# A change to a kernel

A Trainium2 kernel in raw Bass. Each change is traced through the code before it is run; then its result is given, and at the end why.

## The inputs

From the reference program:

~~~python
D_MODEL = 1024
BATCH = 1
SEQ = 1024
DEPTH = 1
PLE_DIM = 256
ATTN_HEADS = 16
HEAD_DIM = 64
ATTN_WIDTH = ATTN_HEADS * HEAD_DIM
POOL_WINDOWS = (2, 4, 8, 16)
N_POOL_GROUPS = len(POOL_WINDOWS)
POOL_GROUP_DIM = 256
POOL_WIDTH = N_POOL_GROUPS * POOL_GROUP_DIM
MIX_WIDTH = ATTN_WIDTH + POOL_WIDTH
Q_BLOCK = 128
EPS = 1e-6
SPLIT_SIZES = (ATTN_WIDTH, ATTN_WIDTH, ATTN_WIDTH, ATTN_WIDTH, ATTN_HEADS, POOL_WIDTH, POOL_WIDTH)
IN_COLS = sum(SPLIT_SIZES)
SPLIT_POINTS = tuple(int(v) for v in np.cumsum(SPLIT_SIZES)[:-1])
kernel_name = "hymba_fox_pool_hybrid"
_drawn_inputs = setup_inputs
def setup_inputs(seed: int = 0) -> dict:
    key = jax.random.key(seed)
    ks = jax.random.split(key, 12)
    f32 = jnp.float32
    x = jax.random.normal(ks[0], (BATCH, SEQ, D_MODEL), f32)
    p = jax.random.normal(ks[1], (DEPTH, BATCH, SEQ, PLE_DIM), f32)
    norm_pre = 1.0 + 0.05 * jax.random.normal(ks[2], (DEPTH, D_MODEL), f32)
    norm_post = 1.0 + 0.05 * jax.random.normal(ks[3], (DEPTH, D_MODEL), f32)
    w_in = jax.random.normal(ks[4], (DEPTH, D_MODEL, IN_COLS), f32) * D_MODEL ** -0.5
    b_f = 3.0 + 0.5 * jax.random.normal(ks[5], (DEPTH, ATTN_HEADS), f32)
    w_pool = jax.random.normal(ks[6], (DEPTH, N_POOL_GROUPS, POOL_GROUP_DIM, POOL_GROUP_DIM), f32) * POOL_GROUP_DIM ** -0.5
    pool_scale = 1.0 + 0.1 * jax.random.normal(ks[7], (DEPTH, POOL_WIDTH), f32)
    w_out = jax.random.normal(ks[8], (DEPTH, MIX_WIDTH, D_MODEL), f32) * MIX_WIDTH ** -0.5
    w_pg = jax.random.normal(ks[9], (DEPTH, D_MODEL, D_MODEL), f32) * D_MODEL ** -0.5
    w_pe = jax.random.normal(ks[10], (DEPTH, PLE_DIM, D_MODEL), f32) * (0.5 * PLE_DIM ** -0.5)
    return {"x": x, "p": p, "norm_pre": norm_pre, "norm_post": norm_post,
            "w_in": w_in, "b_f": b_f, "w_pool": w_pool, "pool_scale": pool_scale,
            "w_out": w_out, "w_pg": w_pg, "w_pe": w_pe}
def setup_inputs(seed=0):
    import zlib
    import numpy as np
    out = dict(_drawn_inputs(seed))
    spreads = {}
    factors = {}
    for name, (base, spread) in spreads.items():
        noise = np.random.default_rng([zlib.crc32(name.encode()), seed]).standard_normal(out[name].shape)
        drawn = base * np.exp(spread * noise) if base else spread * noise
        out[name] = __import__('jax').numpy.asarray(drawn.astype(out[name].dtype))
    for name, factor in factors.items():
        out[name] = (out[name] * factor).astype(out[name].dtype)
    return out
~~~

## The kernel

This version passes the check below. Parts that the changes do not touch are left out, as marked.

~~~python
from contextlib import ExitStack
import concourse.bass as bass
from concourse import mybir
F32 = mybir.dt.float32
F32R = mybir.dt.float32r
BF16 = mybir.dt.bfloat16
ACT = mybir.ActivationFunctionType
ALU = mybir.AluOpType
P = 128
D = 1024
S = 1024
KB = D // P
TB = S // P
HALF = 512
HEADS = 16
DH = 64
PAIRS = HEADS // 2
WINDOWS = (2, 4, 8, 16)
GROUPS = len(WINDOWS)
PAD = max(WINDOWS)
PLE = 256
PB = PLE // P
EPS = 1e-6
SCALE = DH ** -0.5
MASKED = -1e30
COL_Q, COL_K, COL_V, COL_Z = 0, D, 2 * D, 3 * D
COL_F = 4 * D
COL_U = COL_F + HEADS
COL_ZP = COL_U + D
JOB_PAIR = GROUPS
JOB_OUT_POOL = JOB_PAIR + PAIRS
JOB_OUT_ATTN = JOB_OUT_POOL + KB // 4
JOB_PG = JOB_OUT_ATTN + KB // 4
def first_half(job):
    return 2 + 8 * job
TILES = 2 * TB
STEPS = TILES + 3
QUADS = {}
# ... lines 39 to 41 left out
NQUADS = 2 + len(QUADS)
PLAN = [2, 2, 2, 1, 1, 1, 2, 2, 2, 2, 1, 2, 1, 1, 2, 2, 2, 2, 2]
PLAN_LATE = [1, 2, 2, 2, 1, 1, 2, 2, 2, 2, 1, 2, 1, 1, 2, 2, 2, 2, 2]
for _plan in (PLAN, PLAN_LATE):
    assert len(_plan) == STEPS and sum(_plan) == 4 * 2 * (KB // 2)
def quad_first(n):
    return (n - 2, 1) in QUADS
def pieces(plan, n):
    at = sum(plan[:n])
    return [(i // 8, i // 4 % 2, 2 * (i % 4)) for i in range(at, at + plan[n])]
FIRST_UNITS = ((0, 0), (1, 0), (0, 1), (1, 1))
def mix_blocks(n):
    at = 4 * (n + 1)
    return [divmod(i, KB) for i in range(at, min(at + 4, 2 * KB))]
def quad_blocks(n, q):
    return range(4 * q, min(4 * q + 4, n % TB + 1))
def hymba_kernel(nc, x, p, norm_pre, norm_post, w_in, b_f, w_pool, pool_scale, w_out, w_pg, w_pe, ramp, out):
    with ExitStack() as ctx:
        def sem(name):
            return ctx.enter_context(nc.semaphore(name))
        def psum(name, shape):
            return ctx.enter_context(nc.psum_tensor(name, shape, F32))
# ... lines 64 to 66 left out
        def at(name, shape, dt, offset):
            n = 2 if dt == BF16 else 4
            for d in shape[1:]:
                n *= d
            n = (n + 31) // 32 * 32
            assert offset + n <= end, (name, offset + n, end)
            return nc.alloc_sbuf_tensor_at(name, shape, dt, offset=offset), offset + n
        def sb(name, shape, dt=F32):
            t, place[0] = at(name, shape, dt, place[0])
            return t
# ... lines 77 to 79 left out
        w_raw = sb("w_raw", [P, 2, KB, P])
        w_h = sb("w_h", [P, 2, KB, P], F32R)
        w_l = sb("w_l", [P, 2, KB, P], F32R)
        gate = sb("gate", [P, 2, S])
        vT = sb("vT", [P, S])
        ident = sb("ident", [P, P])
        ident_b = sb("ident_b", [P, P], BF16)
        mask_b = sb("mask_b", [P, P], BF16)
        ones = sb("ones", [P, P])
        gpost = sb("gpost", [P, KB])
        pscale = sb("pscale", [P, KB])
        ramp_sb = sb("ramp_sb", [P, GROUPS, PAD])
        bf_sb = sb("bf_sb", [HEADS, 1])
        ssq = sb("ssq", [P, TB])
        rms = sb("rms", [P, TB])
        rinv = sb("rinv", [P, TB])
        eps_sb = sb("eps_sb", [P, 1])
        wait_sb = sb("wait_sb", [P, 1])
        wait_act = sb("wait_act", [P, 1])
        wait_pool = sb("wait_pool", [P, 2])
        neg_max = sb("neg_max", [P, 3])
        den = sb("den", [P, 3])
        rden = sb("rden", [P, 3])
        pv_tmp = sb("pv_tmp", [P, 2, 2 * P])
        pe_raw = sb("pe_raw", [P, 2, PB, P])
        pe_h = sb("pe_h", [P, 2, PB, P], F32R)
        pe_l = sb("pe_l", [P, 2, PB, P], F32R)
        region = place[0]
        q_st, k_st = [], []
        for i in range(2):
            q_st.append(sb(f"q_st{i}", [P, 2, S], F32R))
            k_st.append(sb(f"k_st{i}", [P, 2, S], F32R))
        region2 = place[0]
        k_sw = sb("k_sw", [P, 2, S], F32R)
        pt_h = [sb("pt0_h", [P, 6, 2 * P], F32R), None]
# ... lines 115 to 139 left out
        mix_dram = nc.dram_tensor("mix_scratch", [2 * KB, P, S], F32).ap()
        c8_dram = nc.dram_tensor("c8_scratch", [HEADS, S], F32).ap()
# ... lines 142 to 150 left out
        raw_in = [sem("raw_in0"), sem("raw_in1")]
# ... lines 152 to 171 left out
        w_hi_done = sem("w_hi_done")
        w_lo_done = sem("w_lo_done")
        wp_hi = sem("wp_hi")
        wp_lo = sem("wp_lo")
        pj_ready = sem("pj_ready")
        pj_hi = sem("pj_hi")
        pj_free = sem("pj_free")
# ... lines 179 to 227 left out
        def f32(t):
            return t.bitcast(F32)
        def half(h):
            return slice(h * HALF, (h + 1) * HALF)
        def chunk_col(job, c, pool):
            if pool:
                return job * 256 + ((COL_U if c < 2 else COL_ZP) + P * (c % 2))
            return job * P + (COL_Z, COL_Q, COL_K, COL_V)[c]
        block = ctx.enter_context(nc.Block())
        @block.sync
        def _(sp):
            def load_w(slot, src, split):
                if split is not None:
                    sp.wait_ge(w_lo_done, split)
                sp.dma_start(w_raw[:, slot], src.rearrange("(k p) c -> p k c", p=P)).then_inc(raw_in[slot], 16)
            def load_in(job, c, pool):
                m = (job if pool else job + GROUPS) * 4 + (1 + c)
                split = m - 1 if pool else None if c == 1 else m if c == 0 else m - 1
                load_w((1 + c) % 2, w_in[0, :, bass.ds(chunk_col(job, c, pool), P)], split)
            def load_out(j):
                rows = slice(D, 2 * D) if j < KB else slice(0, D)
                load_w((1 + j) % 2, w_out[0, rows, (j % KB) * P:(j % KB + 1) * P], 4 * JOB_OUT_POOL + j)
            def load_pg(db, par):
                load_w((1 + par) % 2, w_pg[0, :, bass.ds(db * P, P)], db + 4 * JOB_PG)
# ... lines 252 to 263 left out
            def load_wp(g):
                sp.dma_start(wp_raw, w_pool[0, bass.ds(g, 1)].rearrange("g (c p) n -> p (g c) n", p=P)).then_inc(wp_in, 16)
            def store_pool(g):
                for dc in range(2):
                    sp.wait_ge(lin_gated, g * 4 + (2 * dc + 2))
                    sp.dma_start(mix_dram[bass.ds(g * 2 + (KB + dc), 1)].rearrange("a p s -> (a p) s"),
                                 gate[:, dc]).then_inc(gate_stored[dc], 16)
# ... lines 271 to 277 left out
            load_in(1, 1, True)
            def pool_loads(g, last):
                sp.wait_ge(wp_lo, g)
                load_wp(g)
                store_pool(g - 1)
                load_in(g, 2, True)
                load_in(g, 3, True)
                for c in range(2):
                    load_in(0 if last else g + 1, c, not last)
# ... lines 287 to 291 left out
            load_in(0, 3, False)
            def load_cb(pair, hd):
                sp.dma_start(cb[:, hd], c8_dram[bass.ds(pair * 2 + hd, 1), :].broadcast_to([P, S]))\
                  .then_inc(cb_in[hd], 16)
            sp.wait_ge(c8_stored, 16)
            sp.wait_ge(xs_done, TB)
# ... lines 298 to 301 left out
            load_in(1, 1, False)
            def pair_loads(pair, par, last):
                load_in(pair + 1, 2, False)
                load_in(pair + 1, 3, False)
# ... lines 306 to 314 left out
                if last:
                    sp.wait_ge(gate_stored[0], 16 * GROUPS)
                    sp.wait_ge(gate_stored[1], 16 * GROUPS)
                    for h in range(2):
                        sp.wait_ge(pj_ready, first_half(JOB_OUT_POOL) - 1 + h)
                        for y in range(KB):
                            sp.dma_start(hn_l_raw[:, y, half(h)], mix_dram[KB + y, :, half(h)]).then_inc(mix_in[h][y], 16)
# ... lines 322 to 337 left out
            def load_p(i):
                sp.dma_start(p_raw[:], p[0, 0, i * HALF:(i + 1) * HALF].rearrange("(b t) c -> t b c", t=P)).then_inc(p_in, 16)
            def load_pe(db, par):
                sp.dma_start(pe_raw[:, par], w_pe[0, :, bass.ds(db * P, P)].rearrange("(k p) c -> p k c", p=P))\
                  .then_inc(pe_in[par], 16)
# ... lines 343 to 346 left out
            for i in range(TB):
                sp.wait_ge(pj_ready, first_half(JOB_OUT_ATTN) + 2 * i)
                sp.dma_start(x_raw[:, i % 2], x[0, i * P:(i + 1) * P]).then_inc(xr_in[i % 2], 16)
                if i == 0:
# ... lines 351 to 358 left out
            def store_out(u, db, h, b):
                sp.wait_ge(ost_done, u + 1)
                sp.dma_start(out[0, half(h), bass.ds(db * P, P)].rearrange("(b t) c -> t b c", t=P),
                             gate[:, 1, half(b)].rearrange("p (b c) -> p b c", c=P)).then_inc(out_stored[b], 16)
            def gate_loads(db, par):
                load_pg(db + 2, par)
                sp.wait_ge(pe_lo, db + 1)
                load_pe(db + 2, par)
# ... lines 367 to 380 left out
        def _(pe):
            def three(bank, a_h, a_l, b_h, b_l, start, stop, done=None):
                pe.matmul(bank, a_h, b_h, start=start, stop=False)
                pe.matmul(bank, a_h, b_l, start=False, stop=False)
                last = pe.matmul(bank, a_l, b_h, start=False, stop=stop)
                if done is not None:
                    last.then_inc(done, 1)
            def project_f(h, k0, k1):
                for k in range(k0, k1):
                    three(pj[0:HEADS, h], w_h[:, 0, k, 0:HEADS], w_l[:, 0, k, 0:HEADS], hn_h[:, k, half(h)],
                          hn_l[:, k, half(h)], k == 0, k == KB - 1, pj_ready if k == KB - 1 else None)
            def project(slot, h, k0, k1, moving):
                m_h, m_l = moving
                for k in range(k0, k1):
                    three(pj[:, h], w_h[:, slot, k], w_l[:, slot, k], m_h[:, k, half(h)], m_l[:, k, half(h)],
                          k == 0, k == KB - 1, pj_ready if k == KB - 1 else None)
            def piece(job, c, h, k0, k1, moving=(hn_h, hn_l)):
                if k0 == 0:
                    if h == 0:
                        pe.wait_ge(w_lo_done, job * 4 + (c + 2))
                    pe.wait_ge(pj_free, job * 8 + (2 * c + h + 1))
                project((1 + c) % 2, h, k0, k1, moving)
            def transpose_quad(dst, blocks):
                for n, b in enumerate(blocks):
                    last = pe.transpose(dst[:, n, :], b, ident[:])
                return last
            pe.wait_ge(consts, 7)
            def turn_x(i):
                pe.wait_ge(xs_done, i + 1)
                for q in range(2):
                    r = 2 * i + q
                    if r >= 4:
                        pe.wait_ge(xt_lo, r - 3)
                    transpose_quad(ps_bank[:, r % 4].rearrange("p (b t) -> p b t", t=P),
                                   [x_all[:, i, (4 * q + b) * P:(4 * q + b + 1) * P] for b in range(4)])\
                        .then_inc(xt_ready, 1)
# ... lines 417 to 427 left out
            def linear(g):
                pe.wait_ge(pooled, g * 2 + 2)
                pe.wait_ge(wp_lo, g + 1)
                for dc in range(2):
                    for h in range(2):
                        for c in range(2):
                            three(ps_bank[:, 2 * dc + h], wp_h[:, c, dc * P:(dc + 1) * P], wp_l[:, c, dc * P:(dc + 1) * P],
                                  pooled_h[:, c, half(h)], pooled_l[:, c, half(h)], c == 0, c == 1, lin_ready if c else None)
            def job(j):
                for c in range(4):
                    for h in range(2):
                        piece(j, c, h, 0, KB)
# ... lines 440 to 462 left out
            def turn(pair, n, q):
                at_ = pair * NQUADS + QUADS[(n, q)]
                pe.wait_ge(p_ready, pair * TILES + (n + 1))
                pe.wait_ge(t_lo, at_)
                transpose_quad(pt, [e_sb[:, n % 3, b * P:(b + 1) * P] for b in quad_blocks(n, q)]).then_inc(t_ready, 1)
            def turn_v(pair, q):
                if q == 0:
                    pe.wait_ge(pj_free, pair * 8 + (2 + 8 * GROUPS + 8))
                else:
                    pe.wait_ge(t_lo, pair * NQUADS + q)
                transpose_quad(pt, [vT[:, b * P:(b + 1) * P] for b in range(4 * q, 4 * q + 4)]).then_inc(t_ready, 1)
            def values(pair, G):
                hd, g = divmod(G, TB // 2)
                last_quad = QUADS[(2 * G + 1, 1 if 2 * g + 1 >= 4 else 0)]
                pe.wait_ge(t_lo, pair * NQUADS + (last_quad + 1))
                if G >= 1:
                    pe.wait_ge(pv_added, pair * 8 + G)
                top = 2 * g + 1
                for b in range(top + 1):
                    c0 = P if b == top else 0
                    pe.matmul(pv[:, G % 2, c0:], v_s[:, b, hd], pt_h[G % 2][:, b, c0:], start=(b == 0), stop=False)
                    last = pe.matmul(pv[:, G % 2, c0:], v_s[:, b, hd], pt_l[G % 2][:, b, c0:], start=False, stop=(b == top))
                last.then_inc(pv_ready, 1)
            def attend(pair, par, plan, last=False):
                for n in range(STEPS):
                    fill = pieces(plan, n)
                    def filler():
                        if fill:
                            c, h, k0 = fill.pop(0)
                            if last and c == 0:
                                pe.wait_ge(mix_lo_even, h * (KB // 2) + k0 // 2 + 1)
                                pe.wait_ge(mix_lo_odd, h * (KB // 2) + k0 // 2 + 1)
                            piece(pair + (JOB_PAIR + 1), c, h, k0, k0 + 2)
                    if quad_first(n):
                        turn(pair, n - 2, 0)
                    if n < TILES:
                        if n == 0:
                            pe.wait_ge(pj_free, pair * 8 + (first_half(JOB_PAIR) + 6))
                        scores(pair, par, n)
                    if 3 <= n < TILES + 2 and not quad_first(n):
                        turn(pair, n - 2, 0)
                    filler()
                    if n == 0:
                        filler()
                    if n < 2:
                        turn_v(pair, n)
                    elif n == 2:
                        turn(pair, 0, 0)
                    elif quad_first(n):
                        turn(pair, n - 2, 1)
                    elif n == STEPS - 1:
                        values(pair, (n - 4) // 2)
                    while fill:
                        filler()
                    if n >= 4 and n % 2 == 0 and n < STEPS - 1:
                        values(pair, (n - 4) // 2)
# ... lines 519 to 526 left out
            def turn_again(a, c):
                pe.wait_ge(xr_in[c % 2], a * 32 + (c // 2 + 1) * 16)
                for q in range(2):
                    transpose_quad(ps_bank[:, 2 * (c % 2) + q].rearrange("p (b t) -> p b t", t=P),
                                   [x_raw[:, c % 2, (4 * q + b) * P:(4 * q + b + 1) * P] for b in range(4)])\
                        .then_inc(xr_t, 1)
                if c in (1, 2):
                    if c == 1:
                        pe.wait_ge(p_in, a * 16 + 16)
                    transpose_quad((pt[:], pv_bank)[c - 1], [p_raw[:, b, (c - 1) * P:c * P] for b in range(4)])\
                        .then_inc(p_t, 1)
            def sum_squares(h):
                pe.wait_ge(sq_summed, 2 * KB - 1 + h)
                for i in range(4 * h, 4 * h + 4):
                    last = pe.matmul(pj[:, h, i:i + 1], gate[:, 1, i * P:(i + 1) * P], ones[:, 0:1], start=True, stop=True)
                last.then_inc(ssum_ready, 1)
            def spread(h):
                pe.wait_ge(diag_done, h + 1)
                pe.matmul((pt[:], pv_bank)[h].rearrange("p b t -> p (b t)"), ones[:], gate[:, 0, half(h)], start=True, stop=True)\
                  .then_inc(rr_spread, 1)
# ... lines 547 to 563 left out
            piece(JOB_PG - 1, 3, 1, KB - 1, KB, attn)
            def embed(db, par, h, done=None):
                bank = ps_bank[:, 2 * par + h]
                if h == 0:
                    pe.wait_ge(pe_lo, db + 1)
                for k in range(PB):
                    three(bank, pe_h[:, par, k], pe_l[:, par, k], pT_h[:, k, half(h)], pT_l[:, k, half(h)],
                          k == 0, k == PB - 1, done if k == PB - 1 else None)
# ... lines 572 to 575 left out
            sum_squares(1)
            def gate_half(slot, h, b, first=False, done=None, k0=0, k1=KB):
                for k in range(k0, k1):
                    if first:
                        pe.wait_ge(h_lo, h * KB + k + 1)
                    three(pj[:, b], w_h[:, slot, k], w_l[:, slot, k], at_h[:, k, half(h)], at_l[:, k, half(h)],
                          k == 0, k == KB - 1, done if k == KB - 1 else None)
            def turn_out(u, b, first=False):
                pe.wait_ge(oT_done, u + 1)
                if not first:
                    pe.wait_ge(ost_done, u - 1)
                transpose_quad((pt[:], pv_bank)[b], [gate[:, 0, b * HALF + i * P:b * HALF + (i + 1) * P] for i in range(4)])\
                    .then_inc(oT_t, 1)
            for u, (db, h) in enumerate(FIRST_UNITS):
                if u < 2:
                    pe.wait_ge(w_lo_done, 4 * JOB_PG + 2 + db)
                else:
                    pe.wait_ge(sig_done, u - 1)
# ... lines 594 to 601 left out
            with pe.Fori(1, KB // 2) as a:
                for par in range(2):
                    for h in range(2):
                        u = a * 4 + (2 * par + h)
                        if h == 0:
                            pe.wait_ge(w_lo_done, a * 2 + (4 * JOB_PG + 2 + par))
                        pe.wait_ge(sig_done, u - 1)
                        gate_half((1 + par) % 2, h, h)
# ... lines 610 to 615 left out
        def _(act):
            def split_hi(slot, loads):
                act.wait_ge(raw_in[slot], loads * 16)
                act.activation(w_h[:, slot], w_raw[:, slot], ACT.Copy).then_inc(w_hi_done, 1)
            def split_next(job, c):
                act.wait_ge(pj_ready, job * 8 + (2 * c + 2))
                split_hi(c % 2, job * 2 + (c // 2 + 2))
            def x_quads(i):
                for q in range(2):
                    r = 2 * i + q
                    act.wait_ge(xt_ready, r + 1)
                    act.activation(hn_h[:, 4 * q:4 * q + 4, i * P:(i + 1) * P],
                                   ps_bank[:, r % 4].rearrange("p (b t) -> p b t", t=P), ACT.Copy).then_inc(xt_hi, 1)
            act.wait_ge(eps_set, 1)
            act.activation(wait_act[:], eps_sb[:], ACT.Sqrt)
            for i in range(TB):
# ... lines 632 to 637 left out
                if i == 4:
                    act.wait_ge(raw_in[0], 16)
                    act.activation(w_h[:, 0, :, 0:HEADS], w_raw[:, 0, :, 0:HEADS], ACT.Copy).then_inc(w_hi_done, 1)
            x_quads(TB - 2)
            x_quads(TB - 1)
            split_hi(1, 1)
            act.wait_ge(pj_free, 2)
            act.activation(gate[0:HEADS, 1], gate[0:HEADS, 0], ACT.Abs).then_inc(f_act, 1)
            act.wait_ge(f_act, 1)
            act.activation(gate[0:HEADS, 1], gate[0:HEADS, 1], ACT.Exp, scale=-1.0).then_inc(f_act, 1)
            act.wait_ge(f_act, 2)
            act.activation(gate[0:HEADS, 1], gate[0:HEADS, 1], ACT.Ln, bias=1.0).then_inc(f_act, 1)
            def z_half(job, c, h, dst):
                act.wait_ge(pj_ready, job * 8 + (3 + 2 * c + h))
                act.activation(dst, pj[:, h], ACT.Tanh, scale=0.5).then_inc(z_tanh, 1)
            def pool_job(g, first=False):
# ... lines 654 to 668 left out
            with act.Fori(1, GROUPS) as g:
                pool_job(g)
            def evacuate(pair, par, stored, c, h):
                if c == 0 and h == 0:
                    act.wait_ge(gate_stored[par], stored * 16)
                if c == 0:
                    z_half(pair + JOB_PAIR, c, h, gate[:, par, half(h)])
                elif c < 3:
                    act.wait_ge(pj_ready, pair * 8 + (first_half(JOB_PAIR) + 1 + 2 * c + h))
                    for hd in range(2):
                        rows = slice(DH * hd, DH * hd + DH)
                        act.activation((q_st, k_st)[c - 1][par][rows, hd, half(h)], pj[rows, h], ACT.Copy).then_inc(pj_hi, 1)
            for c in range(4):
                split_next(GROUPS, c)
                for h in range(2):
                    evacuate(0, 0, GROUPS, c, h)
            def quad_hi(pair, n, q):
                act.wait_ge(t_ready, pair * NQUADS + (QUADS[(n, q)] + 1))
                G = n // 2
                if G >= 2 and n % 2 == 0 and q == 0:
                    act.wait_ge(pv_ready, pair * 8 + (G - 1))
                bs = quad_blocks(n, q)
                act.activation(pt_h[G % 2][:, bs[0]:bs[-1] + 1, (n % 2) * P:(n % 2 + 1) * P], pt[:, 0:len(bs)], ACT.Copy)\
                   .then_inc(t_hi, 1)
            def v_hi(pair, q):
                act.wait_ge(t_ready, pair * NQUADS + (q + 1))
                act.activation(v_s[:, 4 * q:4 * q + 4, :, 0:DH], pt[:].rearrange("p b (h d) -> p b h d", h=2), ACT.Copy)\
                   .then_inc(t_hi, 1)
            def exps(pair, n):
                act.wait_ge(s_shifted, pair * TILES + (n + 1))
                e = e_sb[:, n % 3, 0:(n % TB + 1) * P]
                act.activation(e, e, ACT.Exp, bias=neg_max[:, n % 3:n % 3 + 1], scale=-1.0,
                               accum_out=den[:, n % 3:n % 3 + 1]).then_inc(e_done, 1)
            def v_copy(pair, G):
                hd = G // 4
                act.wait_ge(pv_ready, pair * 8 + (G + 1))
                if G >= 2:
                    act.wait_ge(attn_gated, pair * 8 + (G - 1))
                act.activation(pv_tmp[DH * hd:DH * hd + DH, G % 2], pv[DH * (1 - hd):DH * (1 - hd) + DH, G % 2], ACT.Copy)\
                   .then_inc(pv_copied, 1)
            def mix_high_pool(y, h):
                act.wait_ge(mix_in[h][y], 16)
                act.activation(hn_h[:, y, half(h)], hn_l_raw[:, y, half(h)], ACT.Copy).then_inc(mix_hi, 1)
            def mix_high_attn(y):
                if y == KB - 1:
                    act.wait_ge(attn_gated, 8 * PAIRS)
                    act.activation(at_h[:, y], gate[:, 1], ACT.Copy).then_inc(mix_hi, 1)
                else:
                    act.wait_ge(mix_in[0][y], 32)
                    act.activation(at_h[:, y], at_l_raw[:, y], ACT.Copy).then_inc(mix_hi, 1)
            def out_copy_pool(c, h, job):
                act.wait_ge(pj_ready, first_half(job) + 2 * c + h + 1)
                act.activation(mixed[:, 4 * (job - JOB_OUT_POOL) + c, half(h)], pj[:, h], ACT.Copy).then_inc(pj_free, 1)
            def attend(pair, nxt, par, stored, plan, last=False):
                def finished(n):
                    for c, h, k0 in pieces(plan, n) if n >= 0 else []:
                        if k0 == KB - 2:
                            if last:
                                out_copy_pool(c, h, JOB_OUT_POOL)
                            else:
                                evacuate(nxt, 1 - par, stored, c, h)
                for n in range(STEPS):
                    fill = pieces(plan, n)
                    if 3 <= n < TILES + 2:
                        quad_hi(pair, n - 2, 0)
                    if n >= 5 and n % 2:
                        v_copy(pair, (n - 5) // 2)
                    finished(n - 1)
                    if quad_first(n):
                        quad_hi(pair, n - 2, 1)
                    if n < TILES:
                        exps(pair, n)
                    if n < 2:
                        v_hi(pair, n)
                    elif n == 2:
                        quad_hi(pair, 0, 0)
                    for h, y in mix_blocks(n) if last else []:
                        mix_high_pool(y, h)
                    for c, h, k0 in fill:
                        if (h, k0) == (0, 0):
                            split_next(pair + (JOB_PAIR + 1), c)
                v_copy(pair, (STEPS - 5) // 2)
                finished(STEPS - 1)
            with act.Fori(0, 3) as a:
                attend(a * 2, a * 2 + 1, 0, a + GROUPS, PLAN)
                attend(a * 2 + 1, a * 2 + 2, 1, a + (GROUPS + 1), PLAN)
            attend(PAIRS - 2, PAIRS - 1, 0, 3 + GROUPS, PLAN)
            for h, y in mix_blocks(-1):
                mix_high_pool(y, h)
            attend(PAIRS - 1, None, 1, None, PLAN_LATE, True)
            for c in range(4):
                split_next(JOB_OUT_POOL + 1, c)
                for y in range(3 * c, min(3 * c + 3, KB)):
                    mix_high_attn(y)
                for h in range(2):
                    out_copy_pool(c, h, JOB_OUT_POOL + 1)
            def turned_again(a, c):
                for q in range(2):
                    act.wait_ge(xr_t, a * 8 + (2 * c + q + 1))
                    act.activation(xT[:, 4 * q:4 * q + 4, bass.ds(a * HALF + c * P, P)],
                                   ps_bank[:, 2 * (c % 2) + q].rearrange("p (b t) -> p b t", t=P), ACT.Copy)\
                       .then_inc(xr_done, 1)
                if c in (1, 2):
                    act.wait_ge(p_t, a * 2 + c)
                    act.activation(pT_h[:, c - 1, bass.ds(a * HALF, HALF)].rearrange("p (b t) -> p b t", t=P),
                                   (pt[:], pv_bank)[c - 1], ACT.Copy).then_inc(p_hi, 1)
            def split_pg(par, loads):
                split_hi((1 + par) % 2, loads)
            def pe_part(par, loads):
                act.wait_ge(pe_in[par], loads * 16)
                act.activation(pe_h[:, par], pe_raw[:, par], ACT.Copy).then_inc(pe_hi, 1)
# ... lines 780 to 785 left out
            def root(h):
                act.wait_ge(ssum_ready, h + 1)
                act.activation(rms[:, 4 * h:4 * h + 4], pj[:, h, 4 * h:4 * h + 4], ACT.Sqrt, bias=eps_sb[:], scale=1.0 / D)\
                   .then_inc(rr_done, 1)
            act.activation(wait_act[:], eps_sb[:], ACT.Sqrt)
            root(0)
            def h_high(n):
                h, k = divmod(n, KB)
                act.wait_ge(h_added, n + 1)
                act.activation(at_h[:, k, half(h)], mixed[:, k, half(h)], ACT.Copy).then_inc(h_hi, 1)
            def sigmoid(u, b, first=False):
                act.wait_ge(gp_ready, u + 1)
                if not first:
                    act.wait_ge(oT_t, u - 1)
                act.activation(gate[:, 0, half(b)], pj[:, b], ACT.Sigmoid).then_inc(sig_done, 1)
            def out_copy(u, b, first=False):
                act.wait_ge(oT_t, u + 1)
                if not first:
                    act.wait_ge(out_stored[b], u * 8 - 8 * b)
                act.activation(gate[:, 1, half(b)].rearrange("p (b c) -> p b c", c=P), (pt[:], pv_bank)[b], ACT.Copy)\
                   .then_inc(ost_done, 1)
            for n in range(2 * KB):
                if n == 1:
                    act.wait_ge(pj_ready, first_half(JOB_PG))
                    split_pg(1, 2 * JOB_PG + 2)
                if n == 5:
# ... lines 812 to 825 left out
            def gate_block(a, par, more):
                for h in range(2):
                    u = a * 4 + (2 * par + h)
                    sigmoid(u, h)
                    if h and more:
                        split_pg(par, a + (2 * JOB_PG + 2 + par))
                        pe_part(par, a + 2)
                    out_copy(u - 2, h)
# ... lines 834 to 841 left out
        def _(pool):
            pool.memset(ident[:], 0.0).then_inc(consts, 1)
            pool.memset(ident_b[:], 0.0).then_inc(consts, 1)
            pool.memset(mask_b[:], 0.0).then_inc(consts, 1)
            pool.memset(ones[:], 1.0).then_inc(consts, 1)
            pool.wait_ge(consts, 4)
            for t in (ident, ident_b):
# ... lines 849 to 852 left out
            def lo(slot, m):
                pool.wait_ge(w_hi_done, m + 1)
                pool.tensor_tensor(w_l[:, slot], w_raw[:, slot], f32(w_h[:, slot]), ALU.subtract).then_inc(w_lo_done, 1)
            pool.wait_ge(g_in, 16)
            for i in range(1, TB, 2):
                pool.wait_ge(x_in[i], 16)
                pool.tensor_tensor(xg[:, i // 2], x_all[:, i], g_pre, ALU.mult).then_inc(xg_done, 1)
                if i == 5:
                    pool.wait_ge(w_hi_done, 1)
                    f_cols = (slice(None), 0, slice(None), slice(0, HEADS))
                    pool.tensor_tensor(w_l[f_cols], w_raw[f_cols], f32(w_h[f_cols]), ALU.subtract).then_inc(w_lo_done, 1)
            lo(1, 1)
            def job_lo(j, c):
                lo(c % 2, j * 4 + (c + 2))
            def pool_job(g):
                job_lo(g, 0)
                pool.wait_ge(wp_hi, g + 1)
                pool.tensor_tensor(wp_l, wp_raw, f32(wp_h), ALU.subtract).then_inc(wp_lo, 1)
                for c in range(1, 4):
                    job_lo(g, c)
            with pool.Fori(0, GROUPS) as g:
                pool_job(g)
            def swap_k(par, hd):
                pool.dma_start(k_sw[DH:P, hd], k_st[par][0:DH, hd]).then_inc(ksw_in[hd], 16)
                pool.dma_start(k_sw[0:DH, hd], k_st[par][DH:P, hd]).then_inc(ksw_in[hd], 16)
            def pair_weights(pair, par):
                for c in range(4):
                    job_lo(pair + (JOB_PAIR + 1), c)
                pool.wait_ge(pj_free, pair * 8 + (first_half(JOB_PAIR + 1) + 6))
                pool.wait_ge(s_ready, pair * TILES + TB)
                pool.tensor_tensor(wait_pool[:, 0:1], ones[:, 0:1], ones[:, 0:1], ALU.subtract)
                swap_k(1 - par, 0)
                pool.wait_ge(s_ready, pair * TILES + TILES)
                pool.tensor_tensor(wait_pool[:, 1:2], ones[:, 0:1], ones[:, 0:1], ALU.subtract)
                swap_k(1 - par, 1)
            for c in range(4):
                job_lo(JOB_PAIR, c)
            pool.wait_ge(pj_free, first_half(JOB_PAIR) + 6)
            swap_k(0, 0)
            swap_k(0, 1)
            with pool.Fori(0, 3) as a:
                pair_weights(a * 2, 0)
                pair_weights(a * 2 + 1, 1)
            pair_weights(PAIRS - 2, 0)
            def mix_low_attn(y):
                pool.wait_ge(mix_hi, 2 * KB + y + 1)
                pool.tensor_tensor(at_l[:, y], at_l_raw[:, y], f32(at_h[:, y]), ALU.subtract).then_inc(mix_lo_even, 1)
            for h in range(2):
                for y in range(0, KB, 2):
                    pool.wait_ge(mix_hi, KB * h + y + 1)
                    pool.tensor_tensor(hn_l[:, y, half(h)], hn_l_raw[:, y, half(h)], f32(hn_h[:, y, half(h)]), ALU.subtract)\
                        .then_inc(mix_lo_even, 1)
            for c in range(4):
                job_lo(JOB_OUT_POOL, c)
            for c in range(4):
                job_lo(JOB_OUT_POOL + 1, c)
                for y in range(3 * c, min(3 * c + 3, KB)):
                    if y % 2 == 0:
                        mix_low_attn(y)
            def pe_low(par, db):
                pool.wait_ge(pe_hi, db + 1)
                pool.tensor_tensor(pe_l[:, par], pe_raw[:, par], f32(pe_h[:, par]), ALU.subtract).then_inc(pe_lo, 1)
            pe_low(0, 0)
            pe_low(1, 1)
            with pool.Fori(JOB_OUT_ATTN, JOB_PG) as j:
                for c in range(4):
                    job_lo(j, c)
            for n in range(2 * KB):
                h, k = divmod(n, KB)
# ... lines 922 to 930 left out
        def _(dve):
            def x_quads(i):
                for q in range(2):
                    r = 2 * i + q
                    dve.wait_ge(xt_hi, r + 1)
                    cols = slice(i * P, (i + 1) * P)
                    dve.tensor_tensor(hn_l[:, 4 * q:4 * q + 4, cols], ps_bank[:, r % 4].rearrange("p (b t) -> p b t", t=P),
                                      f32(hn_h[:, 4 * q:4 * q + 4, cols]), ALU.subtract).then_inc(xt_lo, 1)
            dve.memset(eps_sb[:], EPS).then_inc(eps_set, 1)
            for i in range(TB):
# ... lines 941 to 957 left out
            for h in range(2):
                dve.wait_ge(pj_ready, h + 1)
                if h == 0:
                    dve.wait_ge(ssq_done, TB)
                dve.tensor_scalar(gate[0:HEADS, 0, half(h)], pj[0:HEADS, h], bf_sb[:], -1.0, ALU.add, ALU.mult)\
                   .then_inc(pj_free, 1)
            dve.memset(e_sb[:, 1, 0:PAD], 0.0).then_inc(f_steps, 1)
            dve.wait_ge(f_act, 3)
# ... lines 966 to 973 left out
            def z_half(dst, h, index):
                dve.wait_ge(z_tanh, index + 1)
                dve.scalar_tensor_tensor(out=dst, in0=dst, scalar=1.0, in1=pj[:, h], op0=ALU.add, op1=ALU.mult)\
                   .then_inc(pj_free, 1)
            def gate_linear(g):
                dve.wait_ge(pj_free, 8 * g + 10)
                if g == 0:
                    dve.wait_ge(pscale_half, 1)
                for dc in range(2):
                    for h in range(2):
                        n = 4 * g + 2 * dc + h
                        dve.wait_ge(lin_ready, n + 1)
                        dve.scalar_tensor_tensor(out=gate[:, dc, half(h)], in0=ps_bank[:, 2 * dc + h],
                                                 scalar=pscale[:, 2 * g + dc:2 * g + dc + 1], in1=gate[:, dc, half(h)],
                                                 op0=ALU.mult, op1=ALU.mult).then_inc(lin_gated, 1)
            steps = [0]
            def then(ins):
                ins.then_inc(pool_steps, 1)
                steps[0] += 1
            def pool_window(g, c):
                w = WINDOWS[g]
                u, sums, win = e_sb[:, 0, 0:S], e_sb[:, 1], e_sb[:, 2, 0:S]
                dve.wait_ge(pj_free, 8 * g + 4 + 2 * c)
                if (g, c) == (0, 0):
                    dve.wait_ge(f_steps, 1)
                then(dve.tensor_tensor_scan(sums[:, PAD:], ones[:, 0:1].broadcast_to([P, S]), u, 0.0, ALU.mult, ALU.add))
                dve.wait_ge(pool_steps, steps[0])
                then(dve.tensor_tensor(win, sums[:, PAD:], sums[:, PAD - w:PAD - w + S], ALU.subtract))
                dve.wait_ge(pool_steps, steps[0])
                then(dve.tensor_tensor(win[:, 0:PAD], win[:, 0:PAD], ramp_sb[:, g], ALU.mult))
                dve.wait_ge(pool_steps, steps[0])
                then(dve.scalar_tensor_tensor(out=win, in0=win, scalar=1.0 / w, in1=u, op0=ALU.mult, op1=ALU.subtract))
                dve.wait_ge(pool_steps, steps[0])
                if g > 0:
                    dve.wait_ge(lin_ready, 4 * g)
                then(dve.tensor_copy(pooled_h[:, c], win))
                dve.wait_ge(pool_steps, steps[0])
                dve.tensor_tensor(pooled_l[:, c], win, f32(pooled_h[:, c]), ALU.subtract).then_inc(pooled, 1)
            for g in range(GROUPS):
                if g:
                    gate_linear(g - 1)
                for c in range(4):
                    for h in range(2):
                        if c < 2:
                            dve.wait_ge(pj_ready, 8 * g + 3 + 2 * c + h)
                            dve.tensor_copy(e_sb[:, 0, half(h)], pj[:, h]).then_inc(pj_free, 1)
                        else:
                            z_half(gate[:, c - 2, half(h)], h, 4 * g + 2 * (c - 2) + h)
                    if c < 2:
                        pool_window(g, c)
            gate_linear(GROUPS - 1)
            def evacuate(pair, par, c, h):
                if c == 0:
                    z_half(gate[:, par, half(h)], h, pair * 2 + (4 * GROUPS + h))
                elif c < 3:
                    st = (q_st, k_st)[c - 1][par]
                    for hd in range(2):
                        rows, other = slice(DH * hd, DH * hd + DH), slice(DH * (1 - hd), DH * (1 - hd) + DH)
                        dve.wait_ge(pj_hi, pair * 8 + (4 * c + 2 * h + hd - 3))
                        low = dve.tensor_tensor(st[other, hd, half(h)], pj[rows, h], f32(st[rows, hd, half(h)]), ALU.subtract)
                    low.then_inc(pj_free, 1)
                else:
                    dve.wait_ge(pj_ready, pair * 8 + (8 * GROUPS + 9 + h))
                    dve.tensor_copy(vT[:, half(h)], pj[:, h]).then_inc(pj_free, 1)
            dve.wait_ge(c8_stored, 16)
            for c in range(4):
                for h in range(2):
                    evacuate(0, 0, c, h)
            def wait_scores(pair, n):
                if n % TB == 0:
                    dve.wait_ge(cb_in[n // TB], pair * 16 + 16)
                dve.wait_ge(s_ready, pair * TILES + (n + 1))
                dve.memset(wait_sb[:], 0.0)
            def shift(pair, n):
                hd, w = n // TB, (n % TB + 1) * P
                dve.tensor_tensor_reduce(e_sb[:, n % 3, 0:w], ps[:, n % 2, 0:w], cb[:, hd, 0:w], -SCALE, 3e38,
                                         ALU.add, ALU.min, neg_max[:, n % 3:n % 3 + 1]).then_inc(s_shifted, 1)
            def normalise(pair, n):
                s = slice(n % 3, n % 3 + 1)
                e = e_sb[:, n % 3, 0:(n % TB + 1) * P]
                dve.wait_ge(e_done, pair * TILES + (n + 1))
                dve.reciprocal(rden[:, s], den[:, s]).then_inc(rden_done, 1)
                dve.wait_ge(rden_done, pair * TILES + (n + 1))
                dve.tensor_scalar(e, e, rden[:, s], 0.5, ALU.mult, ALU.mult).then_inc(p_ready, 1)
            def quad_lo(pair, n, q):
                G, bs = n // 2, quad_blocks(n, q)
                at_ = (slice(None), slice(bs[0], bs[-1] + 1), slice((n % 2) * P, (n % 2 + 1) * P))
                dve.wait_ge(t_hi, pair * NQUADS + (QUADS[(n, q)] + 1))
                dve.tensor_tensor(pt_l[G % 2][at_], pt[:, 0:len(bs)], f32(pt_h[G % 2][at_]), ALU.subtract)\
                   .then_inc(t_lo, 1)
            def v_lo(pair, q):
                dve.wait_ge(t_hi, pair * NQUADS + (q + 1))
                dve.tensor_tensor(v_s[:, 4 * q:4 * q + 4, :, DH:P], pt[:].rearrange("p b (h d) -> p b h d", h=2),
                                  f32(v_s[:, 4 * q:4 * q + 4, :, 0:DH]), ALU.subtract).then_inc(t_lo, 1)
            def add_and_gate(pair, par, G):
                hd = G // 4
                rows = slice(DH * hd, DH * hd + DH)
                cols = slice((G % 4) * 2 * P, (G % 4 + 1) * 2 * P)
                dve.wait_ge(pv_copied, pair * 8 + (G + 1))
                dve.tensor_tensor(pv_tmp[rows, G % 2], pv[rows, G % 2], pv_tmp[rows, G % 2], ALU.add).then_inc(pv_added, 1)
                dve.wait_ge(pv_added, pair * 8 + (G + 1))
                dve.tensor_tensor(gate[rows, par, cols], gate[rows, par, cols], pv_tmp[rows, G % 2], ALU.mult)\
                   .then_inc(attn_gated, 1)
            def mix_low_pool(y, h):
                dve.wait_ge(mix_hi, KB * h + y + 1)
                dve.tensor_tensor(hn_l[:, y, half(h)], hn_l_raw[:, y, half(h)], f32(hn_h[:, y, half(h)]), ALU.subtract)\
                   .then_inc(mix_lo_odd, 1)
            def mix_low_attn(y):
                dve.wait_ge(mix_hi, 2 * KB + y + 1)
                src = gate[:, 1] if y == KB - 1 else at_l_raw[:, y]
                dve.tensor_tensor(at_l[:, y], src, f32(at_h[:, y]), ALU.subtract).then_inc(mix_lo_odd, 1)
            def attend(pair, nxt, par, plan, last=False):
                def finished(n):
                    done = [(c, h) for c, h, k0 in pieces(plan, n) if k0 == KB - 2] if n >= 0 and not last else []
                    for c, h in done:
                        evacuate(nxt, 1 - par, c, h)
                    return done
                for n in range(STEPS):
                    if quad_first(n):
                        quad_lo(pair, n - 2, 0)
                    if n < TILES:
                        wait_scores(pair, n)
                        shift(pair, n)
                    if 3 <= n < TILES + 2 and not quad_first(n):
                        quad_lo(pair, n - 2, 0)
                    turn = n >= 5 and n % 2
                    if not finished(n - 1) and turn:
                        add_and_gate(pair, par, (n - 5) // 2)
                        turn = False
                    if quad_first(n):
                        quad_lo(pair, n - 2, 1)
                    if n < TILES:
                        normalise(pair, n)
                    if n < 2:
                        v_lo(pair, n)
                    elif n == 2:
                        quad_lo(pair, 0, 0)
                    if turn:
                        add_and_gate(pair, par, (n - 5) // 2)
                    for h, y in mix_blocks(n) if last else []:
                        if y % 2:
                            mix_low_pool(y, h)
                add_and_gate(pair, par, (STEPS - 5) // 2)
                finished(STEPS - 1)
            with dve.Fori(0, 3) as a:
                attend(a * 2, a * 2 + 1, 0, PLAN)
                attend(a * 2 + 1, a * 2 + 2, 1, PLAN)
            attend(PAIRS - 2, PAIRS - 1, 0, PLAN)
            for h, y in mix_blocks(-1):
                if y % 2:
                    mix_low_pool(y, h)
            attend(PAIRS - 1, None, 1, PLAN_LATE, True)
            for y in range(1, KB, 2):
                mix_low_attn(y)
            dve.wait_ge(mix_lo_odd, KB + KB // 2)
            dve.memset(gate[:, 1], 0.0).then_inc(sum_zeroed, 1)
            dve.wait_ge(sum_zeroed, 1)
            dve.wait_ge(pj_free, first_half(JOB_OUT_ATTN))
            def p_low(c, a):
                dve.wait_ge(p_hi, a * 2 + c)
                cols = bass.ds(a * HALF, HALF)
                dve.tensor_tensor(pT_l[:, c - 1, cols].rearrange("p (b t) -> p b t", t=P), (pt[:], pv_bank)[c - 1],
                                  f32(pT_h[:, c - 1, cols]).rearrange("p (b t) -> p b t", t=P), ALU.subtract)\
                   .then_inc(p_lo, 1)
            def out_half(a, c, h):
                n = a * 8 + (2 * c + h)
                m = mixed[:, bass.ds(a * 4 + c, 1), half(h)].rearrange("p a s -> p (a s)")
                dve.wait_ge(pj_ready, n + (first_half(JOB_OUT_ATTN) + 1))
                dve.tensor_tensor(m, pj[:, h], m, ALU.add).then_inc(pj_free, 1)
                dve.wait_ge(pj_free, n + (first_half(JOB_OUT_ATTN) + 1))
                dve.tensor_tensor(vT[:, half(h)], m, m, ALU.mult).then_inc(squared, 1)
                dve.wait_ge(squared, n + 1)
                dve.tensor_tensor(gate[:, 1, half(h)], gate[:, 1, half(h)], vT[:, half(h)], ALU.add)\
                   .then_inc(sq_summed, 1)
            def out_chunk(a, c):
                for h in range(2):
                    out_half(a, c, h)
                if c in (1, 2):
                    p_low(c, a)
# ... lines 1153 to 1158 left out
            def inverse(h):
                dve.wait_ge(rr_done, h + 1)
                dve.reciprocal(rinv[:, 4 * h:4 * h + 4], rms[:, 4 * h:4 * h + 4]).then_inc(rr_inv, 1)
                dve.wait_ge(rr_inv, h + 1)
                for i in range(4 * h, 4 * h + 4):
                    last = dve.tensor_scalar(gate[:, 0, i * P:(i + 1) * P], ident[:], rinv[:, i:i + 1], None, ALU.mult)
                last.then_inc(diag_done, 1)
            def scale(n):
                h, k = divmod(n, KB)
                if k == 0:
                    dve.wait_ge(rr_spread, h + 1)
                dve.scalar_tensor_tensor(out=mixed[:, k, half(h)], in0=mixed[:, k, half(h)], scalar=gpost[:, k:k + 1],
                                         in1=(pt[:], pv_bank)[h].rearrange("p b t -> p (b t)"),
                                         op0=ALU.mult, op1=ALU.mult).then_inc(h_scaled, 1)
            def h_low(n):
                h, k = divmod(n, KB)
                dve.wait_ge(h_hi, n + 1)
                dve.tensor_tensor(at_l[:, k, half(h)], mixed[:, k, half(h)], f32(at_h[:, k, half(h)]), ALU.subtract)\
                   .then_inc(h_lo, 1)
# ... lines 1178 to 1187 left out
            def finish(u, db, par, h, b):
                g = gate[:, 0, half(b)]
                dve.wait_ge(sig_done, u + 1)
                dve.tensor_tensor(g, ps_bank[:, 2 * par + h], g, ALU.mult).then_inc(gp_mul, 1)
                dve.wait_ge(gp_mul, u + 1)
                dve.tensor_tensor(g, g, mixed[:, bass.ds(db, 1), half(h)].rearrange("p a s -> p (a s)"), ALU.add)\
                   .then_inc(oT_done, 1)
# ... lines 1195 to 1200 left out
_INS = ["x", "p", "norm_pre", "norm_post", "w_in", "b_f", "w_pool", "pool_scale", "w_out", "w_pg", "w_pe"]
def kernel(**inputs):
# ... lines 1203 to 1208 left out
    for name in _INS:
        a = np.ascontiguousarray(inputs[name])
        arrays[f"in_{name}"] = a
        args.append(nc.dram_tensor(f"in_{name}", a.shape, mb.dt.from_np(a.dtype), kind="ExternalInput").ap())
# ... lines 1213 to 1216 left out
    args.append(nc.dram_tensor("in_ramp", ramp.shape, mb.dt.float32, kind="ExternalInput").ap())
    args.append(nc.dram_tensor("out_0", (1, 1024, 1024), mb.dt.float32, kind="ExternalOutput").ap())
# ... lines 1219 to 1222 left out
~~~

## The check

Each version is built for the chip and then run in the instruction-level simulator with its race detector on. The run must end, and the outputs must be finite and agree with the reference within bounds. A version can fail by a data race, a semaphore race, a deadlock, NaN or inf, wrong values, a read of memory that it has not written, or a refusal by the build. The simulator fills memory that was never written with NaN and refuses most reads of bytes that still belong to an earlier tile.

## Change 1, to the kernel above

~~~diff
--- before.py
+++ after.py
@@ -96,7 +96,7 @@
         eps_sb = sb("eps_sb", [P, 1])
         wait_sb = sb("wait_sb", [P, 1])
         wait_act = sb("wait_act", [P, 1])
-        wait_pool = sb("wait_pool", [P, 2])
+        wait_pool = sb("wait_pool", [P, 3])
         neg_max = sb("neg_max", [P, 3])
         den = sb("den", [P, 3])
         rden = sb("rden", [P, 3])
@@ -744,9 +744,6 @@
                         quad_hi(pair, 0, 0)
                     for h, y in mix_blocks(n) if last else []:
                         mix_high_pool(y, h)
-                    for c, h, k0 in fill:
-                        if (h, k0) == (0, 0):
-                            split_next(pair + (JOB_PAIR + 1), c)
                 v_copy(pair, (STEPS - 5) // 2)
                 finished(STEPS - 1)
             with act.Fori(0, 3) as a:
@@ -756,6 +753,7 @@
             for h, y in mix_blocks(-1):
                 mix_high_pool(y, h)
             attend(PAIRS - 1, None, 1, None, PLAN_LATE, True)
+            act.wait_ge(w_lo_done, 4 * (JOB_OUT_POOL + 1) + 2)
             for c in range(4):
                 split_next(JOB_OUT_POOL + 1, c)
                 for y in range(3 * c, min(3 * c + 3, KB)):
@@ -875,9 +873,15 @@
             def swap_k(par, hd):
                 pool.dma_start(k_sw[DH:P, hd], k_st[par][0:DH, hd]).then_inc(ksw_in[hd], 16)
                 pool.dma_start(k_sw[0:DH, hd], k_st[par][DH:P, hd]).then_inc(ksw_in[hd], 16)
+            def job_split(job, c):
+                pool.wait_ge(pj_ready, job * 8 + (2 * c + 2))
+                pool.wait_ge(raw_in[c % 2], job * 32 + (16 * (c // 2) + 32))
+                pool.tensor_tensor(wait_pool[:, 2:3], ones[:, 0:1], ones[:, 0:1], ALU.subtract)
+                pool.tensor_copy(w_h[:, c % 2], w_raw[:, c % 2]).then_inc(w_hi_done, 1)
+                job_lo(job, c)
             def pair_weights(pair, par):
                 for c in range(4):
-                    job_lo(pair + (JOB_PAIR + 1), c)
+                    job_split(pair + (JOB_PAIR + 1), c)
                 pool.wait_ge(pj_free, pair * 8 + (first_half(JOB_PAIR + 1) + 6))
                 pool.wait_ge(s_ready, pair * TILES + TB)
                 pool.tensor_tensor(wait_pool[:, 0:1], ones[:, 0:1], ones[:, 0:1], ALU.subtract)
@@ -903,7 +907,7 @@
                     pool.tensor_tensor(hn_l[:, y, half(h)], hn_l_raw[:, y, half(h)], f32(hn_h[:, y, half(h)]), ALU.subtract)\
                         .then_inc(mix_lo_even, 1)
             for c in range(4):
-                job_lo(JOB_OUT_POOL, c)
+                job_split(JOB_OUT_POOL, c)
             for c in range(4):
                 job_lo(JOB_OUT_POOL + 1, c)
                 for y in range(3 * c, min(3 * c + 3, KB)):
~~~

### Trace

1. Hunks in order.
   - `wait_pool` grows from `[P, 2]` to `[P, 3]`.
   - ACT's `attend` loses the loop that calls `split_next(pair + (JOB_PAIR + 1), c)`. This removes waits on `pj_ready` and `raw_in`, a write of `w_h`, and an increment of `w_hi_done`.
   - ACT gains `act.wait_ge(w_lo_done, 4 * (JOB_OUT_POOL + 1) + 2)` after the last `attend`.
   - Pool gains `job_split`: waits on `pj_ready` and `raw_in`, a one-column write of `wait_pool[:, 2:3]`, a copy `w_raw` to `w_h` with `w_hi_done`, then `job_lo`.
   - `pair_weights` and the `JOB_OUT_POOL` loop call `job_split` in place of `job_lo`.

2. Space and names. `at` rounds bytes up to 32: 2 floats give 8 to 32, 3 floats give 12 to 32, so no address moves. Column 2 is inside the new shape. `job_lo` is defined above `job_split`, and the `fill` left in ACT's `attend` is still assigned and merely unused there.

3. Operand legality. `pool.tensor_copy(w_h[:, c % 2], w_raw[:, c % 2])` reads and writes SBUF only, so the skill's rule that GPSIMD cannot access PSUM is not touched. The output is F32R from F32. Pool already writes F32R in `lo`, and DVE already uses `tensor_copy(pooled_h[:, c], win)` for the same split. The Trainium skill does not say how the rounding of such a copy on Pool is done. The low part is computed afterwards from whatever `w_h` then holds, so the pair still sums to the raw weight up to the rounding of the low part.

4. Count of `w_hi_done`. The forget columns give 1, and `split_hi(1, 1)` gives 2. `split_next(j, c)` brings it to `4j + c + 3`. The four calls with `GROUPS` (job 4) on ACT end at 22. Pool's `job_lo(JOB_PAIR, 3)` waits `m + 1` with m = 16+3+2 = 21, so 22.

   The next increment is Pool's own in `job_split(5, 0)`, giving 23; its `job_lo(5, 0)` waits 20+0+2+1 = 23. A middle trip, job 8, c = 2: the increment gives 37 and the wait asks 37. The last Pool one, job 12, c = 3: 54 and 54.

   Could an ACT increment overlap a Pool one and satisfy the wait early? At the first handover Pool has waited for 22, and ACT has no other split inside `attend`. That side closes.

5. The handover back. After `attend(PAIRS - 1, ...)` ACT waits `w_lo_done` at 4·13+2 = 54. `w_lo_done` counts 1 for the forget columns, 2 for `lo(1, 1)`, then `4j + c + 3` for each `job_lo(j, c)`; job 12, c = 3 gives 54. That increment is on Pool's subtraction, which came after Pool's wait for `w_hi_done` 54. ACT's next increment, `split_next(13, 0)`, gives 55, and Pool's `job_lo(13, 0)` waits 52+2+1 = 55. The two incrementing engines are therefore ordered at both ends.

6. Data waits of `job_split`. The removed `split_hi(c % 2, job * 2 + (c // 2 + 2))` waited `loads * 16`, that is `job*32 + 16*(c//2) + 32`; the new line has exactly that. Job 5, c = 0: 192 on `raw_in[0]`. Job 12, c = 3: 384+16+32 = 432 on `raw_in[1]`. `pj_ready` at `job*8 + 2c + 2` is also the old value: job 5, c = 0 asks 42, and two forget increments plus five jobs of eight are 42, so the last reader of slot 0 (chunk 3 of job 4, slot (1+3)%2 = 0) has finished. For c = 1 it asks 44, both halves of chunk 0 in slot 1.

7. Does PE still see the new `w_h`? `piece` waits `w_lo_done` at `job*4 + c + 2`. Chunk 1 of job 5 asks 23, which is `job_lo(5, 0)`. That subtraction started after the wait on the copy's `w_hi_done`, so it covers both `w_h` and `w_l`. The skill's GPSIMD page warns that consecutive Pool instructions are no barrier between its cores; here the copy and the subtraction are separated by a completion wait, and they use the same partitions.

8. Overwrite of `w_raw`. Could SP refill a slot while Pool copies from it? `load_in` for pairs waits for `split`: chunk c = 2 of job 5 has m = (1+4)*4+3 = 23 and waits 22, the subtraction for chunk 0 in that slot. c = 0 waits m, one more than its own slot needs, which serves the following c = 1 with `None`. Since the subtraction follows the copy by semaphore, the same wait covers the new reader. `pair_loads` is partly left out, so the order of its remaining lines is not judged here.

9. The dummy writes to `wait_pool[:, 2:3]` repeat for each c on one engine. Each Q7 core owns fixed partitions, and the previous dummy is followed on that core by a copy and subtraction whose completion is awaited through `w_hi_done` for the copy. Nothing else reads the column, and columns 0 and 1 are separate bytes.

10. What ordering did ACT lose with the removed waits? `evacuate` carries its own `pj_ready` for c = 0 through `z_half` and for c = 1, 2 directly, and those values exceed the removed ones (job 5, c = 0, h = 0: 43 against 42). PE's in-order completion of matmuls covers the older `scores` reads of `q_st` and `k_st`; the body of `scores` is left out. `out_copy_pool` has its own `pj_ready`.

    For `mix_high_pool`, `hn_h` must be free of job 11's reads. It waits `mix_in[h][y]`, and SP starts that load after `pj_ready` 97 + h, the last use of each half. Nothing hung on the split's waits there.

11. Deadlock in the pairs? Pool reached `lo` at the same place before, and the hi part waits only for PE and SP. In `pair_weights(0, 0)` the c = 3 split needs `pj_ready` 48, chunk 2 of job 5, which PE issues within the same `attend` after `w_lo_done` 24 from c = 1. No wait on a later Pool action appears.

12. Deadlock in the last pair? Pool does all even `mix_low` blocks first, needing `mix_hi` 15. ACT reaches 16 by step n = 2 of its last `attend` (four blocks before it, then four each at n = 0, 1, 2). PLAN_LATE sums 1, 3, 5, 7, 8, so PE's first piece of chunk 1 is at n = 5 and waits `w_lo_done` 51 from `job_split(12, 0)`. Chunk 0 needs 50, from `job_split(11, 3)` in `pair_weights(PAIRS - 2, 0)`, before the mixing.

    `job_split(12, 3)` needs `pj_ready` 104, chunk 2 done, and `raw_in[1]` 432. `load_out(4)` waits 48+4 = 52, produced by `job_split(12, 1)`. ACT's new wait for 54 stands after everything in `attend`, and no link of this chain needs an ACT action beyond it; chunk 3 itself needs only 53.

13. Weighing. No failing line was found in the printed code. The riskiest new access is Pool's write of `w_h` while PE reads the same slot, closed by `pool.wait_ge(pj_ready, job * 8 + (2 * c + 2))`. The shared `w_hi_done` is closed by Pool's wait for 22 and ACT's wait for 54. What remains is the unseen part of `pair_loads` and the rounding of the Pool copy. The forecast is a pass.

Verdict before the run: it passes the check (chance of passing: 90 in 100).

### Result

The version passed the check.

## Why change 1 passed

A near version failed with a semaphore race:

~~~text
SemaphoreRace: Activation (I-5827) increments semaphore 153:w_hi_done from 54 to 55 and is not ordered after Pool (I-6463)'s wait for it >= 54, which can be met by Pool (I-6461) (incremented it to 54) and also by this update: on hardware the wait may pass after either.
~~~

From that version to this one (the hunks that bear on the fault; 7 others are left out):

~~~diff
--- before.py
+++ after.py
@@ -754,4 +754,5 @@
                 mix_high_pool(y, h)
             attend(PAIRS - 1, None, 1, None, PLAN_LATE, True)
+            act.wait_ge(w_lo_done, 4 * (JOB_OUT_POOL + 1) + 2)
             for c in range(4):
                 split_next(JOB_OUT_POOL + 1, c)
~~~

The fragile place is the hand-back of `w_hi_done` from Pool to ACT after job 12. Pool's `job_split(JOB_OUT_POOL, 3)` increments it to 54, and its `job_lo` waits for 54 (m = 53, so `m + 1`). ACT's next increment, in `split_next(JOB_OUT_POOL + 1, 0)`, makes it 55.

That call's own waits follow neither Pool's wait nor its increment to 54. `pj_ready` 106 needs chunk 3 of job 12, which needs only `w_lo_done` 53. `raw_in[0]` 448 counts the `load_out(5)` load, which also asks only 53.

The line that orders the two is `act.wait_ge(w_lo_done, 4 * (JOB_OUT_POOL + 1) + 2)`, a wait for 54. That value comes only from Pool's subtraction, issued after its wait on `w_hi_done` passed.

The near version lacks this line. Its message names exactly this pair: Activation raising `w_hi_done` from 54 to 55, unordered with Pool's wait for 54. The message gives the deciding rule: an increment that can also meet another engine's wait must be ordered after that wait or after the increments that the wait counted.

In the first direction Pool's own wait for 22 in `job_lo(JOB_PAIR, 3)` precedes its increment to 23. The seven other hunks between the two versions are not printed here; the message speaks only of `w_hi_done`, whose order the printed line settles.

The trace in hindsight. The forecast was right. Step 5 decided it: the wait for 54, followed by the increment to 55, is the very pair in the near version's message. It did not show why `pj_ready` 106 and `raw_in[0]` 448 would be too weak alone, and step 13 ranked the `w_h` overwrite above this hand-back. Steps 8 and 10 rested partly on the left-out `pair_loads` and `scores`; the pass shows no race there in the simulator. It also shows that the Pool copy's rounding stays within the check's bounds. The chip is not run.

To carry over. When some increments of a counted semaphore move to another engine, check at each hand-over that the new incrementer is ordered after the last wait on the old count or after the increments which that wait counted, not merely after the data it needs.
